# A change to a kernel

A Trainium2 kernel in Tile. Each change is traced through the code before it is run; then its result is given, and at the end why.

## The inputs

From the reference program:

~~~python
D_MODEL = 1024
BATCH = 1
SEQ = 1024
DEPTH = 1
FOX_HEADS = 8
FOX_DIM = 64
FOX_W = FOX_HEADS * FOX_DIM
DSA_HEADS = 8
DSA_DIM = 64
DSA_W = DSA_HEADS * DSA_DIM
IDX_HEADS = 8
IDX_DIM = 64
TOPK_MAX = 256
D_FF = 2816
QB = 128
ALPHA = (2.0 * DEPTH) ** 0.25
BETA = (8.0 * DEPTH) ** -0.25
LN_EPS = 1e-5
NEG_INF = -1e30
IDX_SCALE = (IDX_HEADS ** -0.5) * (IDX_DIM ** -0.5)
IN_WIDTHS = (FOX_W, FOX_W, FOX_W, FOX_HEADS,
             DSA_W, DSA_W, DSA_W, IDX_HEADS * IDX_DIM, IDX_DIM, IDX_HEADS,
             D_MODEL, D_MODEL)
IN_SCALES = (1.0, 1.0, BETA, 1.0,
             1.0, 1.0, BETA, 1.0, 1.0, 1.0,
             1.0, 1.0)
N_IN = sum(IN_WIDTHS)
kernel_name = "fox_dsa_gated_hybrid_deepnorm"
_drawn_inputs = setup_inputs
def setup_inputs(seed: int = 0) -> dict:
    key = jax.random.key(seed)
    keys = jax.random.split(key, 32)
    f32 = jnp.float32
    def nrm(k, shape, fan_in, scale=1.0):
        return jax.random.normal(k, shape, f32) * (scale * fan_in ** -0.5)
    x = jax.random.normal(keys[0], (BATCH, SEQ, D_MODEL), f32)
    in_keys = jax.random.split(keys[1], len(IN_WIDTHS))
    w_in = jnp.concatenate(
        [nrm(kk, (DEPTH, D_MODEL, w), D_MODEL, s)
         for kk, w, s in zip(in_keys, IN_WIDTHS, IN_SCALES)], axis=-1)
    b_forget = jax.random.uniform(keys[2], (DEPTH, FOX_HEADS), f32, 1.0, 6.0)
    w_branch_a = nrm(keys[3], (DEPTH, FOX_W, D_MODEL), FOX_W)
    w_branch_b = nrm(keys[4], (DEPTH, DSA_W, D_MODEL), DSA_W)
    w_out = nrm(keys[5], (DEPTH, D_MODEL, D_MODEL), D_MODEL, BETA)
    ln1_g = 1.0 + 0.02 * jax.random.normal(keys[6], (DEPTH, D_MODEL), f32)
    ln1_b = 0.02 * jax.random.normal(keys[7], (DEPTH, D_MODEL), f32)
    w_ffn_in = nrm(keys[8], (DEPTH, D_MODEL, 2 * D_FF), D_MODEL, BETA)
    w_ffn_out = nrm(keys[9], (DEPTH, D_FF, D_MODEL), D_FF, BETA)
    ln2_g = 1.0 + 0.02 * jax.random.normal(keys[10], (DEPTH, D_MODEL), f32)
    ln2_b = 0.02 * jax.random.normal(keys[11], (DEPTH, D_MODEL), f32)
    return {"x": x, "w_in": w_in, "b_forget": b_forget,
            "w_branch_a": w_branch_a, "w_branch_b": w_branch_b, "w_out": w_out,
            "ln1_g": ln1_g, "ln1_b": ln1_b,
            "w_ffn_in": w_ffn_in, "w_ffn_out": w_ffn_out,
            "ln2_g": ln2_g, "ln2_b": ln2_b}
def setup_inputs(seed=0):
    import zlib
    import numpy as np
    out = dict(_drawn_inputs(seed))
    spreads = {}
    factors = {'ln1_g': 2.732, 'ln1_b': 2.854, 'ln2_g': 2.926, 'ln2_b': 2.83}
    for name, (base, spread) in spreads.items():
        noise = np.random.default_rng([zlib.crc32(name.encode()), seed]).standard_normal(out[name].shape)
        drawn = base * np.exp(spread * noise) if base else spread * noise
        out[name] = __import__('jax').numpy.asarray(drawn.astype(out[name].dtype))
    for name, factor in factors.items():
        out[name] = (out[name] * factor).astype(out[name].dtype)
    return out
~~~

## The kernel

This version passes the check below.

~~~python
from contextlib import ExitStack
from itertools import chain
import concourse.bass as bass
import concourse.tile as tile
from concourse import mybir
from concourse._compat import with_exitstack
F32 = mybir.dt.float32
F32R = mybir.dt.float32r
BF = mybir.dt.bfloat16
I32 = mybir.dt.int32
AF = mybir.ActivationFunctionType
OP = mybir.AluOpType
AX = mybir.AxisListType
PS = bass.MemoryType.PSUM
DR = bass.MemoryType.DRAM
L = 1024
D = 1024
KT = 8
H = 8
NB = 8
FC = 22
ALPHA = 2.0 ** 0.25
LN_EPS = 1e-5
NEG = -1e30
SENT = -3e38
BIG = 2.0 ** 100
TOPK = 256
IDXT = 7
LAG = 2
W = (1, 1, 1, 1)
PW = 512
BIS = ((7, 6, 5),)
IDX_SCALE = (8 ** -0.5) * (64 ** -0.5)
NMM, NT = 2, 2
AHEAD, LASTC, HURRY = 3, 8, 100
NG = (1, 1, 2, 2, 2, 2, 2, 4)
ORDER = (3, 0, 2, 1)
PHB, PLB = 3, 3
A1 = (1, 2, 2, 2)
VD, LEAD, KSEL = 4, 5, 31
C_FQ, C_FK, C_FV, C_DQ, C_DK, C_DV, C_IQ, C_GA, C_GB, C_MISC = 0, 4, 8, 12, 16, 20, 24, 28, 36, 44
@with_exitstack
def trunk_kernel(ctx: ExitStack, tc: tile.TileContext, xT, xn, wt, wbr, wout, wfi, wfo,
                 lnp, bf, alq, alk, out):
    nc = tc.nc
    te, dve, act, pool, sp = nc.tensor, nc.vector, nc.scalar, nc.gpsimd, nc.sync
    def open_pool(name, bufs=1, **kw):
        s = ExitStack()
        p = s.enter_context(tc.tile_pool(name=name, bufs=bufs, reuse_waits="tile", **kw))
        return p, s
    cst, _c = open_pool("cst")
    ctx.enter_context(_c)
    dram, _d = open_pool("dram", space=DR)
    ctx.enter_context(_d)
    wp, _w = open_pool("wp")
    ctx.enter_context(_w)
    xm, _x = open_pool("xm")
    def f(ap):
        return ap.bitcast(F32)
    jp = wp.tile([128, 128], I32, name="jp", tag="wraw", bufs=2)
    pool.iota(jp, pattern=[[1, 128]], base=0, channel_multiplier=-1)
    identf = cst.tile([128, 128], F32, name="identf")
    dve.tensor_scalar(identf, jp, 0.0, None, op0=OP.is_equal)
    identb = cst.tile([128, 128], BF, name="identb")
    dve.tensor_copy(identb, identf)
    cmask = cst.tile([128, 128], BF, name="cmask")
    dve.tensor_scalar(cmask, jp, 0.0, NEG, op0=OP.is_gt, op1=OP.mult)
    sgn = cst.tile([128, 6, 8], F32, name="sgn")
    wab = cst.tile([128, 6, 8], F32, name="wab")
    epsb = cst.tile([128, 1], F32, name="epsb")
    dve.memset(epsb, LN_EPS)
    def load_w(src, hi=None, lo=None):
        raw = wp.tile([128, 1024], F32, name="wraw", tag="wraw", bufs=2)
        sp.dma_start(raw, src)
        if hi is None:
            hi = wp.tile([128, 1024], F32R, name="whi", tag="whi", bufs=2)
            lo = wp.tile([128, 1024], F32R, name="wlo", tag="wlo", bufs=2)
        act.activation(hi, raw, AF.Copy)
        pool.tensor_tensor(lo, raw, f(hi), op=OP.subtract)
        return hi, lo
    def mm3(ps, terms, first=True, last=True):
        n = len(terms)
        for i, (ah, al, bh, bl) in enumerate(terms):
            te.matmul(ps, ah, bh, start=(first and i == 0), stop=False)
            te.matmul(ps, al, bh, start=False, stop=False)
            te.matmul(ps, ah, bl, start=False, stop=(last and i == n - 1))
    XH, XL = [], []
    for h in range(2):
        XH.append(xm.tile([128, KT, 512], F32R, name=f"xh{h}", tag="x", bufs=4))
        XL.append(xm.tile([128, KT, 512], F32R, name=f"xl{h}", tag="x", bufs=4))
    def proj_half(ps, w, half, m=128, c0=0, n=512):
        hi, lo = w
        mm3(ps, [(hi[:, k * 128:k * 128 + m], lo[:, k * 128:k * 128 + m],
                  XH[half][:, k, c0:c0 + n], XL[half][:, k, c0:c0 + n]) for k in range(KT)])
    psA, _psA = open_pool("psA", space=PS)
    def ps_mm():
        return psA.tile([128, 512], F32, name="mm", tag="mm", bufs=NMM)
    def ps_s(nch):
        return psA.tile([128, nch, 512], F32, name="S", tag=f"S{nch}", bufs=1)
    odr = [dram.tile([4, 128, L], F32, name=f"odr{b}") for b in range(2)]
    gdr = [dram.tile([8, 128, L], F32, name=f"gdr{b}") for b in range(2)]
    fbd = dram.tile([H, 8, L], F32, name="fbd")
    ald = dram.tile([H, 2, L], F32, name="ald")
    alkd = dram.tile([2, L], F32, name="alkd")
    ydr = [dram.tile([128, D], F32, name=f"ydr{t}") for t in range(NB)]
    PAIRS = FC // 2
    abd = [[dram.tile([128, 2, 512], F32, name=f"abd{p}_{j}") for j in range(PAIRS)] for p in range(8)]
    mk, _mk = open_pool("mk")
    SM = {i: mk.tile([128, 128 * (i + 1)], F32, name=f"sm{i}") for i in range(2, 8)}
    stk, _stk = open_pool("stk")
    idx, _idx = open_pool("idx")
    def load_raw(src):
        raw = wp.tile([128, 1024], F32, name="wraw", tag="wraw", bufs=2)
        sp.dma_start(raw, src)
        return raw
    def split_w(raw, eng):
        hi = wp.tile([128, 1024], F32R, name="whi", tag="whi", bufs=2)
        lo = wp.tile([128, 1024], F32R, name="wlo", tag="wlo", bufs=2)
        act.activation(hi, raw, AF.Copy)
        eng.tensor_tensor(lo, raw, f(hi), op=OP.subtract)
        return hi, lo
    rawm = load_raw(wt[C_MISC])
    for h in range(2):
        for k in range(KT):
            xr = idx.tile([128, 512], F32, name="xr", tag=("t4", "r")[k % 2], bufs=(4, 3)[k % 2])
            sp.dma_start(xr, xT[k][:, h * 512:h * 512 + 512])
            act.activation(XH[h][:, k, :], xr, AF.Copy)
            dve.tensor_tensor(XL[h][:, k, :], xr, f(XH[h][:, k, :]), op=OP.subtract)
            if h == 0 and k == 0:
                whm, wlm = split_w(rawm, dve)
        if h == 0:
            raw0 = load_raw(wt[C_IQ])
    ik1 = idx.tile([128, L], F32R, name="ik1")
    ik2 = idx.tile([128, L], F32R, name="ik2")
    iwT = idx.tile([8, L], F32, name="iwT", tag="t4", bufs=4)
    bft = cst.tile([128, 1], F32, name="bft")
    sp.dma_start(bft[32:40], bf)
    z = idx.tile([128, L], F32, name="z", tag="t4", bufs=4)
    for h in range(2):
        s = slice(h * 512, h * 512 + 512)
        ps = ps_mm()
        proj_half(ps, (whm, wlm), h)
        act.activation(ik1[64:128, s], ps[64:128], AF.Copy)
        dve.tensor_tensor(ik2[64:128, s], ps[64:128], f(ik1[64:128, s]), op=OP.subtract)
        act.activation(iwT[0:8, s], ps[0:8], AF.Copy, scale=IDX_SCALE)
        dve.tensor_scalar(z[32:40, s], ps[32:40], bft[32:40], None, op0=OP.add)
    sp.dma_start(f(ik1[0:64]), f(ik1[64:128]))
    sp.dma_start(f(ik2[0:64]), f(ik2[64:128]))
    pw = psA.tile([128, 6, 8], F32, name="pw", tag="T", bufs=NT)
    for b in range(6):
        te.transpose(pw[:, b, :], iwT[0:8, (b + 2) * 128:(b + 3) * 128], identf[0:8, 0:8])
    act.activation(wab, pw, AF.Abs)
    act.activation(sgn, pw, AF.Sign)
    R = slice(32, 40)
    def t4(name):
        return idx.tile([128, L], F32, name=name, tag="t4", bufs=4)
    e = t4("e")
    act.activation(e[R], z[R], AF.Abs)
    act.activation(e[R], e[R], AF.Exp, scale=-1.0)
    u = t4("u")
    dve.tensor_scalar(u[R], e[R], 1.0, None, op0=OP.add)
    ln = t4("ln")
    act.activation(ln[R], u[R], AF.Ln)
    dve.scalar_tensor_tensor(e[R], u[R], 1.0, e[R], op0=OP.subtract, op1=OP.subtract)
    act.activation(u[R], ln[R], AF.Exp, scale=-1.0)
    dve.tensor_tensor(e[R], e[R], u[R], op=OP.mult)
    dve.tensor_tensor(ln[R], ln[R], e[R], op=OP.subtract)
    dve.scalar_tensor_tensor(z[R], z[R], 0.0, ln[R], op0=OP.min, op1=OP.subtract)
    one = idx.tile([128, 128], F32, name="one")
    dve.memset(one, 1.0)
    cs = e
    for b in range(NB):
        s = slice(b * 128, b * 128 + 128)
        dve.tensor_tensor_scan(cs[R, s], one[R], z[R, s], 0.0, op0=OP.mult, op1=OP.add)
    tot = cst.tile([128, NB], F32, name="tot")
    off = cst.tile([128, NB], F32, name="off")
    dve.tensor_copy(tot[R], cs[R].rearrange("p (b t) -> p b t", b=NB)[:, :, 127])
    dve.tensor_tensor_scan(off[R], one[R, :NB], tot[R], 0.0, op0=OP.mult, op1=OP.add)
    dve.tensor_tensor(off[R], off[R], tot[R], op=OP.subtract)
    dve.tensor_tensor(cs[R].rearrange("p (b t) -> p b t", b=NB),
                      cs[R].rearrange("p (b t) -> p b t", b=NB),
                      off[R][:, :, None].to_broadcast([8, NB, 128]), op=OP.add)
    rr = [idx.tile([128, L], F32R, name=f"rr{i}", tag="t4", bufs=4) for i in range(2)]
    act.activation(rr[0][R], cs[R], AF.Copy)
    dve.tensor_tensor(rr[1][R], cs[R], f(rr[0][R]), op=OP.subtract)
    sp.dma_start(fbd[:, 0, :], f(rr[0][R]))
    sp.dma_start(fbd[:, 1, :], f(rr[1][R]))
    r2 = [idx.tile([128, L], F32R, name=f"r2{i}", tag="t4", bufs=4) for i in range(2)]
    for i in range(2):
        act.activation(r2[i][R], f(rr[i][R]), AF.Copy, scale=-1.0)
        sp.dma_start(fbd[:, 6 + i, :], f(r2[i][R]))
    on = idx.tile([128, L], F32R, name="on", tag="t4", bufs=4)
    act.activation(on[R], cs[R], AF.Copy, scale=0.0, bias=1.0)
    for r in (2, 3, 4, 5):
        sp.dma_start(fbd[:, r, :], f(on[R]))
    ar = idx.tile([128, L], F32, name="ar", tag="t4", bufs=4)
    sp.dma_start(ar[0:16], alq)
    sp.dma_start(ar[32:34], alk)
    arr = idx.tile([128, L], F32R, name="arr", tag="t4", bufs=4)
    act.activation(arr[0:16], ar[0:16], AF.Copy)
    act.activation(arr[32:34], ar[32:34], AF.Copy)
    sp.dma_start(ald.rearrange("h r t -> (h r) t"), f(arr[0:16]))
    sp.dma_start(alkd, f(arr[32:34]))
    for c in range(4):
        w = split_w(raw0, pool) if c == 0 else load_w(wt[C_IQ + c])
        iq = [idx.tile([128, 768], F32R, name="iq", tag="iq", bufs=4) for _ in range(2)]
        for q, (half, c0, n, d0) in enumerate(((0, 256, 256, 0), (1, 0, 512, 256))):
            ps = ps_mm()
            proj_half(ps[:, :n], w, half, c0=c0, n=n)
            for a in range(2):
                src = ps[a * 64:a * 64 + 64, :n]
                t = iq[a][:, d0:d0 + n]
                act.activation(t[0:64], src, AF.Copy)
                dve.tensor_tensor(t[64:128], src, f(t[0:64]), op=OP.subtract)
        for a in range(2):
            h = 2 * c + a
            for i in range(2, 8):
                n = 128 * (i + 1)
                nch = 1 if n <= 512 else 2
                m = n // nch
                if nch == 1 and i == 2:
                    S = [psA.tile([128, 512], F32, name="S", tag="O", bufs=1)]
                elif i == IDXT:
                    S = [psA.tile([128, 512], F32, name="S", tag="T", bufs=NT) for _ in range(2)]
                else:
                    S = [ps_s(nch)]
                lq = iq[a][:, (i - 2) * 128:(i - 1) * 128]
                r = idx.tile([128, L], F32, name="r", tag="r", bufs=3)
                rv = r[:, :n].rearrange("p (a b) -> p a b", a=nch)
                for x in range(nch):
                    o = S[x][:, :m] if len(S) == nch == 2 else (S[0][:, x, :m] if nch == 2 or i == 3 else S[0][:, :m])
                    te.matmul(o, lq, ik1[:, x * m:x * m + m], start=True, stop=False)
                    te.matmul(o, lq, ik2[:, x * m:x * m + m], start=False, stop=True)
                    if len(S) == nch:
                        act.activation(rv[:, x], o, AF.Relu, scale=wab[:, i - 2, h:h + 1])
                if len(S) < nch:
                    act.activation(rv, S[0][:, :, :m], AF.Relu, scale=wab[:, i - 2, h:h + 1])
                if h == 0:
                    dve.tensor_scalar(SM[i], r[:, :n], sgn[:, i - 2, h:h + 1], None, op0=OP.mult)
                else:
                    dve.scalar_tensor_tensor(SM[i], r[:, :n], sgn[:, i - 2, h:h + 1], SM[i],
                                             op0=OP.mult, op1=OP.add)
    for i in range(2, 8):
        dg = SM[i][:, i * 128:]
        pool.affine_select(dg, dg, pattern=[[-1, 128]], base=0, channel_multiplier=1,
                           compare_op=OP.is_ge, fill=NEG)
    _idx.close()
    def select_by_max(i):
        for _ in range(TOPK // 8):
            m8 = mk.tile([128, 8], F32, name="m8", tag="m8", bufs=2)
            dve.max(m8, SM[i])
            dve.match_replace(SM[i], m8, SM[i], SENT)
        dve.tensor_scalar(SM[i], SM[i], SENT, -BIG, op0=OP.not_equal, op1=OP.mult)
    def select_by_bisection(blocks, tag):
        nb = len(blocks)
        def st(n, dt=I32):
            return mk.tile([128, nb], dt, name=f"{n}{tag}")
        u, mp, nt, a, u1, v1, t = (st(n) for n in ("u", "mp", "nt", "a", "u1", "v1", "t"))
        s, thr, k = (st(n, F32) for n in ("s", "thr", "k"))
        for x, i in enumerate(blocks):
            dve.memset(thr[:, x:x + 1], float(2 * TOPK - 1 - 128 * (i + 1)))
        def count(bias):
            for x, i in enumerate(blocks):
                j = at.tile([128, L], BF, name="junk", tag="junk", bufs=1)
                act.activation(j[:, :128 * (i + 1)], SM[i], AF.Sign, bias=bias(x), accum_out=s[:, x:x + 1])
            dve.tensor_tensor(a, s, thr, op=OP.is_ge)
        count(lambda x: 0.0)
        dve.tensor_scalar(u, a, 31, None, op0=OP.logical_shift_left)
        dve.tensor_scalar(mp, a, 1, None, op0=OP.subtract)
        dve.tensor_scalar(mp, mp, 0x7FFFFFFF, None, op0=OP.bitwise_and)
        for b in range(30, -1, -1):
            dve.scalar_tensor_tensor(nt, u, 1 << b, mp, op0=OP.bitwise_or, op1=OP.bitwise_xor)
            count(lambda x: f(nt)[:, x:x + 1])
            dve.scalar_tensor_tensor(u, a, b, u, op0=OP.logical_shift_left, op1=OP.bitwise_or)
        dve.tensor_scalar(u1, u, 0xFFFF, None, op0=OP.bitwise_and)
        dve.tensor_scalar(u1, u1, 1, None, op0=OP.add)
        dve.tensor_scalar(t, u, 16, None, op0=OP.logical_shift_right)
        dve.tensor_scalar(v1, u1, 16, None, op0=OP.logical_shift_right)
        dve.tensor_tensor(t, t, v1, op=OP.add)
        dve.tensor_scalar(u1, u1, 0xFFFF, None, op0=OP.bitwise_and)
        dve.scalar_tensor_tensor(u1, t, 16, u1, op0=OP.logical_shift_left, op1=OP.bitwise_or)
        dve.tensor_scalar(mp, mp, -0x80000000, None, op0=OP.bitwise_xor)
        dve.tensor_tensor(v1, u1, mp, op=OP.bitwise_xor)
        for x, i in enumerate(blocks):
            j = at.tile([128, L], BF, name="junk", tag="junk", bufs=1)
            dve.tensor_scalar(j[:, :128 * (i + 1)], SM[i], f(v1)[:, x:x + 1], 0.0, op0=OP.is_ge, op1=OP.add,
                              accum_out=s[:, x:x + 1])
        dve.tensor_scalar(a, s, float(TOPK), None, op0=OP.is_ge)
        dve.tensor_scalar(a, a, 31, 31, op0=OP.logical_shift_left, op1=OP.arith_shift_right)
        dve.tensor_tensor(v1, u, u1, op=OP.bitwise_xor)
        dve.tensor_tensor(v1, v1, a, op=OP.bitwise_and)
        dve.tensor_tensor(v1, v1, u, op=OP.bitwise_xor)
        dve.tensor_tensor(v1, v1, mp, op=OP.bitwise_xor)
        dve.tensor_scalar(t, v1, 0x7FFFFFFF, None, op0=OP.bitwise_and)
        dve.tensor_scalar(k, f(t), 2.0 ** -126, None, op0=OP.is_ge)
        dve.tensor_tensor(k, k, f(v1), op=OP.mult)
        for x, i in enumerate(blocks):
            S, ki, ci = SM[i], k[:, x:x + 1], s[:, x:x + 1]
            j = at.tile([128, L], BF, name="junk", tag="junk", bufs=1)
            dve.tensor_scalar(j[:, :128 * (i + 1)], S, ki, 0.0, op0=OP.is_gt, op1=OP.add, accum_out=ci)
            dve.tensor_scalar(ci, ci, -1.0, float(TOPK), op0=OP.mult, op1=OP.add)
            for c in range(0, 128 * (i + 1), 512):
                m = min(512, 128 * (i + 1) - c)
                Sc = S[:, c:c + m]
                e = at.tile([128, 512], BF, name="e", tag="e")[:, :m]
                cum = at.tile([128, 512], F32, name="cum", tag="cum")[:, :m]
                dve.tensor_scalar(e, Sc, ki, None, op0=OP.is_equal)
                dve.tensor_tensor_scan(cum, e, e, 0.0, op0=OP.add, op1=OP.max)
                dve.scalar_tensor_tensor(e, cum, ci, e, op0=OP.is_le, op1=OP.mult)
                if c + m < 128 * (i + 1):
                    dve.tensor_tensor(ci, ci, cum[:, m - 1:m], op=OP.subtract)
                dve.scalar_tensor_tensor(Sc, Sc, ki, e, op0=OP.is_gt, op1=OP.add)
                dve.tensor_scalar(Sc, Sc, BIG, BIG, op0=OP.mult, op1=OP.subtract)
    at, _at = open_pool("at")
    def proj_steps(ps, w, half):
        hi, lo = w
        for k in range(KT):
            mm3(ps, [(hi[:, k * 128:k * 128 + 128], lo[:, k * 128:k * 128 + 128],
                      XH[half][:, k], XL[half][:, k])], k == 0, k == KT - 1)
            yield
    def gate(br, c):
        w = load_w(wt[(C_GA, C_GB)[br] + c])
        for h in range(2):
            ps = ps_mm()
            yield from proj_steps(ps, w, h)
            g = at.tile([128, 512], F32, name="g", tag="g", bufs=2)
            act.activation(g, ps, AF.Tanh, scale=0.5)
            sp.dma_start(gdr[br][c, :, h * 512:h * 512 + 512], g)
    def project(br, pr, made):
        qc, kc, vc = ((C_FQ, C_FK, C_FV), (C_DQ, C_DK, C_DV))[br]
        T = [[stk.tile([128, L], F32R, name=nm, tag=nm, bufs=3) for nm in ("Q1", "K1", "Q2", "K2")]
             for _ in range(2)]
        w = load_w(wt[qc + pr])
        for h in range(2):
            s = slice(h * 512, h * 512 + 512)
            ps = ps_mm()
            yield from proj_steps(ps, w, h)
            for a in range(2):
                Q1 = T[a][0]
                src = ps[a * 64:a * 64 + 64]
                act.activation(Q1[0:64, s], src, AF.Copy, scale=0.125)
                dve.scalar_tensor_tensor(Q1[64:128, s], src, 0.125, f(Q1[0:64, s]),
                                         op0=OP.mult, op1=OP.subtract)
        w = load_w(wt[kc + pr])
        for h in range(2):
            s = slice(h * 512, h * 512 + 512)
            ps = ps_mm()
            yield from proj_steps(ps, w, h)
            for a in range(2):
                K1, K2 = T[a][1], T[a][3]
                src = ps[a * 64:a * 64 + 64]
                act.activation(K1[0:64, s], src, AF.Copy)
                dve.tensor_tensor(K2[0:64, s], src, f(K1[0:64, s]), op=OP.subtract)
        for a in range(2):
            hd = 2 * pr + a
            Q1, K1, Q2, K2 = T[a]
            sp.dma_start(f(Q2[0:64]), f(Q1[0:64]))
            sp.dma_start(f(K1[64:128]), f(K1[0:64]))
            if br == 0:
                sp.dma_start(f(Q2[64:68]), fbd[hd, 0:4])
                sp.dma_start(f(K2[64:68]), fbd[hd, 4:8])
            else:
                sp.dma_start(f(Q2[64:66]), ald[hd])
                sp.dma_start(f(K2[64:66]), alkd)
        V = [at.tile([128, NB, 128], F32R, name="V", tag="V", bufs=3) for _ in range(2)]
        made += [t + [v] for t, v in zip(T, V)]
        w = load_w(wt[vc + pr])
        vT = []
        def turn_v(h):
            tv = ps_mm().rearrange("p (t c) -> p t c", t=4)
            for t in range(4):
                te.transpose(tv[:, t, :], vT[h][:, t * 128:t * 128 + 128], identf)
            for a in range(2):
                src = tv[:, :, a * 64:a * 64 + 64]
                hv = V[a][:, h * 4:h * 4 + 4, 0:64]
                act.activation(hv, src, AF.Copy)
                dve.tensor_tensor(V[a][:, h * 4:h * 4 + 4, 64:128], src, f(hv), op=OP.subtract)
        for h in range(2):
            ps = ps_mm()
            for k, _ in enumerate(proj_steps(ps, w, h)):
                if h and k == VD:
                    turn_v(0)
                yield
            vT.append(at.tile([128, 512], F32, name="vT", tag="g", bufs=2))
            act.activation(vT[h], ps, AF.Copy)
        late.append(lambda: turn_v(1))
    def weigh(br, G, P, Q1, K1, Q2, K2):
        nb = 4 if br == 0 else 2
        if True:
            for i in (2 * G, 2 * G + 1):
                n = 128 * (i + 1)
                nn = max(n, 256)
                nch = 1 if n <= 512 else 2
                m = nn // nch
                S = ps_s(nch)
                qs = slice(i * 128, i * 128 + 128)
                diag = br == 0 or i < 2
                d0 = i * 128 - (nch - 1) * m
                for x in range(nch):
                    ks = slice(x * m, x * m + m)
                    te.matmul(S[:, x, :m], Q1[:, qs], K1[:, ks], start=True, stop=False)
                    if diag and x == nch - 1:
                        te.matmul(S[:, x, d0:d0 + 128], identb, cmask, start=False, stop=False)
                    te.matmul(S[:, x, :m], Q2[:64 + nb, qs], K2[:64 + nb, ks], start=False, stop=True)
                m = n // nch
                Sv = S[:, :nch, :m]
                p = at.tile([128, L], F32, name="p", tag="p", bufs=4)[:, :n]
                pv = p.rearrange("p (a b) -> p a b", a=nch)
                st = at.tile([128, 4], F32, name="st", tag="st", bufs=6)
                if diag:
                    dve.tensor_reduce(st[:, 1:2], Sv, axis=AX.XY, op=OP.max, negate=True)
                    act.activation(pv, Sv, AF.Exp, bias=st[:, 1:2], accum_out=st[:, 2:3])
                else:
                    dve.tensor_tensor_reduce(pv, Sv, SM[i].rearrange("p (a b) -> p a b", a=nch), 1.0, SENT,
                                             op0=OP.add, op1=OP.max, accum_out=st[:, 0:1])
                    dve.tensor_scalar(st[:, 1:2], st[:, 0:1], -1.0, None, op0=OP.mult)
                    act.activation(p, p, AF.Exp, bias=st[:, 1:2], accum_out=st[:, 2:3])
                dve.reciprocal(st[:, 3:4], st[:, 2:3])
                for c in range(0, n, PW):
                    pc = p[:, c:min(n, c + PW)]
                    pool.tensor_scalar(pc, pc, st[:, 3:4], 1.0, op0=OP.mult, op1=OP.mult)
                P.append(p)
                yield
    def average(br, hd, G, P, V):
        if True:
            O = psA.tile([128, 256], F32, name="O", tag="O", bufs=1)
            def turn(y):
                T = psA.tile([128, 512], F32, name="T", tag="T", bufs=NT)
                ph = at.tile([128, 512], F32R, name="ph", tag="ph", bufs=PHB)
                pl = at.tile([128, 512], F32R, name="pl", tag="pl", bufs=PLB)
                last = y == G
                blocks = [(1, 0, 0), (2, 0, 1), (3, 1, 1)] if last else \
                    [(0, 0, 0), (1, 0, 1), (2, 1, 0), (3, 1, 1)]
                if last:
                    blocks = [(2, 0, 0), (3, 0, 1), (1, 1, 1)]
                    c = 128
                    pool.memset(f(ph[:, 0:128]), 0.0)
                    pool.memset(f(pl[:, 0:128]), 0.0)
                else:
                    c = 0
                for s, jj, qq in blocks:
                    j = 2 * y + jj
                    te.transpose(T[:, s * 128:s * 128 + 128], P[qq][:, j * 128:j * 128 + 128], identf)
                act.activation(ph[:, c:], T[:, c:], AF.Copy)
                dve.tensor_tensor(pl[:, c:], T[:, c:], f(ph[:, c:]), op=OP.subtract)
                return last, ph, pl
            def gather(y, last, ph, pl):
                for jj in range(2):
                    j = 2 * y + jj
                    r0 = ((1 - jj) if last else jj) * 256
                    te.matmul(O, V[:, j, :], ph[:, r0:r0 + 256], start=(j == 0), stop=False)
                    te.matmul(O, V[:, j, :], pl[:, r0:r0 + 256], start=False, stop=(last and jj == 1))
            ready = []
            for y in range(G + 1):
                ready.append(turn(y))
                yield
                if len(ready) > LAG:
                    gather(y - LAG, *ready.pop(0))
                    if y < G or ready:
                        yield
            while ready:
                gather(G + 1 - len(ready), *ready.pop(0))
                if ready:
                    yield
            o = at.tile([64, 256], F32, name="o", tag="o", bufs=3)
            act.activation(o, O[64:128], AF.Copy)
            dve.tensor_tensor(o, O[0:64], o, op=OP.add)
            r0 = (hd % 2) * 64
            sp.dma_start(odr[br][hd // 2, r0:r0 + 64, G * 256:G * 256 + 256], o)
            yield
    gates = [gate(br, c) for br in range(2) for c in range(8)]
    units = [[] for _ in range(8)]
    late = []
    def filler():
        count = 0
        for n in range(8):
            for g in [gates.pop(0) for _ in range(NG[n])] + \
                    ([project(*divmod(n + 1, 4), units[n + 1])] if n < 7 else []):
                for _ in g:
                    count += 1
                    if late and count >= VD:
                        late.pop()()
                    yield
                count = 0
        while late:
            late.pop()()
    total = [16 * g + (48 if n < 7 else 0) for n, g in enumerate(NG)]
    done = [0]
    def fill(work, upto):
        while done[0] < upto:
            done[0] += 1
            next(work, None)
    def scores(k, P):
        n, a, G = todo[k]
        return weigh(n // 4, G, P, *units[n][a][:4])
    todo = [(n, a, G) for n in range(8) for a in range(2) for G in ORDER]
    order = tc.manual_schedule(engines={te.engine})
    order.__enter__()
    for _ in project(0, 0, units[0]):
        pass
    work = filler()
    P = []
    for _ in scores(0, P):
        fill(work, done[0] + LEAD)
    lead = done[0]
    for k, (n, a, G) in enumerate(todo):
        Pn = []
        ahead = scores(k + 1, Pn) if k < 63 else iter(())
        back = average(n // 4, 2 * (n % 4) + a, G, P, units[n][a][4])
        nb = 2 * (G + 1)
        slots = [back] * nb
        slots.insert(A1[G], ahead)
        slots.insert(0, ahead)
        if k == KSEL:
            for blocks in BIS:
                select_by_bisection(blocks, blocks[0])
            for i in range(2, 8):
                if not any(i in blocks for blocks in BIS):
                    select_by_max(i)
        at0 = done[0]
        part = sum(W[g] for _, _, g in todo[8 * n:k + 1])
        goal = sum(total[:n]) + total[n] * part // (2 * sum(W)) + lead * (64 - k) // 64
        for x, g in enumerate(slots):
            next(g, None)
            fill(work, at0 + (goal - at0) * (x + 1) // len(slots))
        for g in (ahead, back):
            for _ in g:
                pass
        P = Pn
    for _ in work:
        pass
    order.__exit__(None, None, None)
    _at.close()
    _psA.close()
    psB, _psB = open_pool("psB", space=PS)
    def ps_b():
        return psB.tile([128, 512], F32, name="ob", tag="ob", bufs=4)
    _stk.close()
    _mk.close()
    bp, _bp = open_pool("bp")
    wo, _wo = open_pool("wo", side="right")
    WOH, WOL = [], []
    for k in range(KT):
        WOH.append(wo.tile([128, D], F32R, name=f"woh{k}"))
        WOL.append(wo.tile([128, D], F32R, name=f"wol{k}"))
    def load_raw_b(src, shape):
        raw = bp.tile(shape, F32, name="braw", tag="braw", bufs=2)
        sp.dma_start(raw, src)
        return raw
    def load_o(o, br, s):
        for k in range(0, 4, 2):
            raw = load_raw_b(odr[br][k:k + 2, :, s].rearrange("k p t -> p k t"), [128, 2, 512])
            act.activation(o[:, 0, k:k + 2], raw, AF.Copy)
            dve.tensor_tensor(o[:, 1, k:k + 2], raw, f(o[:, 0, k:k + 2]), op=OP.subtract)
    def load_wb(br, c2):
        raw = load_raw(wbr[br, c2])
        wh, wl = (wp.tile([128, 1024], F32R, name=n, tag=n, bufs=2) for n in ("whi", "wlo"))
        act.activation(wh, raw, AF.Copy)
        pool.tensor_tensor(wl[:, 0:512], raw[:, 0:512], f(wh[:, 0:512]), op=OP.subtract)
        dve.tensor_tensor(wl[:, 512:1024], raw[:, 512:1024], f(wh[:, 512:1024]), op=OP.subtract)
        return wh, wl
    MH, ML, WB = [None] * 2, [None] * 2, [None] * 2
    for h in (1, 0):
        s = slice(h * 512, h * 512 + 512)
        if h:
            O = [xm.tile([128, 2, 4, 512], F32R, name=f"oh{br}", tag="x", bufs=4) for br in range(2)]
        else:
            O = [bp.tile([128, 2, 4, 512], F32R, name=f"ol{br}") for br in range(2)]
        MH[h] = xm.tile([128, KT, 512], F32R, name=f"mh{h}", tag="x", bufs=4)
        ML[h] = xm.tile([128, KT, 512], F32R, name=f"ml{h}", tag="x", bufs=4)
        load_o(O[0], 0, s)
        load_o(O[1], 1, s)
        for c2 in (range(4) if h else range(3, -1, -1)):
            m = []
            for br in range(2):
                if h or c2 < 3:
                    with tc.high_priority(offset=HURRY):
                        WB[br] = load_wb(br, c2)
                wh, wl = WB[br]
                for x in range(2):
                    c = 2 * c2 + x
                    g = bp.tile([128, 512], F32, name="g", tag="g", bufs=7)
                    sp.dma_start(g, gdr[br][c, :, s])
                    ps = ps_b()
                    mm3(ps, [(wh[:, b0:b0 + 128], wl[:, b0:b0 + 128], O[br][:, 0, k], O[br][:, 1, k])
                             for k, b0 in enumerate(range(x * 512, x * 512 + 512, 128))])
                    dve.scalar_tensor_tensor(g, g, 1.0, ps, op0=OP.add, op1=OP.mult)
                    m.append(g)
                    if br:
                        dve.tensor_tensor(g, g, m[x], op=OP.add)
                        act.activation(MH[h][:, c], g, AF.Copy, scale=0.5)
                        dve.scalar_tensor_tensor(ML[h][:, c], g, 0.5, f(MH[h][:, c]),
                                                 op0=OP.mult, op1=OP.subtract)
            k = c2 + 4 * (1 - h)
            raw = load_raw_b(wout[k * 128:k * 128 + 128], [128, 1024])
            act.activation(WOH[k], raw, AF.Copy)
            pool.tensor_tensor(WOL[k], raw, f(WOH[k]), op=OP.subtract)
    _bp.close()
    order = tc.manual_schedule(engines={te.engine})
    order.__enter__()
    fin, _fin = open_pool("fin")
    TOK = [(t + 4) % NB for t in range(NB)]
    Y = [fin.tile([128, D], F32, name=f"y{t}") for t in range(NB)]
    for t in range(NB):
        sp.dma_start(Y[t], xn[TOK[t] * 128:TOK[t] * 128 + 128])
    def ln_vec(pool_, i):
        v = pool_.tile([128, D], F32, name=f"ln{i}")
        sp.dma_start(v, lnp[i:i + 1].to_broadcast([128, D]))
        return v
    def add_half(y, ns, ps, bs, n):
        dve.scalar_tensor_tensor(y[:, ns], y[:, ns], ALPHA, ps, op0=OP.mult, op1=OP.add)
        dve.bn_stats(bs[:, n, :], y[:, ns])
    def layer_norm(pool_, y, bs, g, b, spread=False):
        mv = pool_.tile([128, 6], F32, name="mv", tag="mv", bufs=2)
        dve.bn_aggr(mv[:, 0:2], bs)
        act.activation(mv[:, 2:3], mv[:, 1:2], AF.Sqrt, bias=epsb)
        dve.reciprocal(mv[:, 3:4], mv[:, 2:3])
        dve.tensor_scalar(mv[:, 4:5], mv[:, 1:2], LN_EPS, mv[:, 3:4], op0=OP.add, op1=OP.mult)
        dve.scalar_tensor_tensor(mv[:, 5:6], mv[:, 4:5], -0.5, mv[:, 3:4], op0=OP.mult, op1=OP.mult)
        dve.scalar_tensor_tensor(mv[:, 4:5], mv[:, 5:6], 1.5, mv[:, 3:4], op0=OP.add, op1=OP.mult)
        for n in range(2):
            ns = slice(n * 512, n * 512 + 512)
            dve.scalar_tensor_tensor(y[:, ns], y[:, ns], mv[:, 0:1], g[:, ns], op0=OP.subtract, op1=OP.mult)
            if spread:
                act.activation(y[:, ns], y[:, ns], AF.Copy, scale=mv[:, 4:5])
                pool.tensor_tensor(y[:, ns], y[:, ns], b[:, ns], op=OP.add)
            else:
                dve.scalar_tensor_tensor(y[:, ns], y[:, ns], mv[:, 4:5], b[:, ns], op0=OP.mult, op1=OP.add)
            yield ns
    def turn(src, h, l):
        tp = psB.tile([128, 4, 128], F32, name="tp", tag="tp", bufs=4)
        for k in range(4):
            te.transpose(tp[:, k, :], src[:, k * 128:k * 128 + 128], identf)
        act.activation(h, tp, AF.Copy)
        dve.tensor_tensor(l, tp, f(h), op=OP.subtract)
    x0h = xm.tile([128, KT, 512], F32R, name="x0h", tag="x", bufs=4)
    x0l = xm.tile([128, KT, 512], F32R, name="x0l", tag="x", bufs=4)
    x1h = xm.tile([128, KT, 512], F32R, name="x1h", tag="x", bufs=4)
    x1l = xm.tile([128, KT, 512], F32R, name="x1l", tag="x", bufs=4)
    B11, B21 = ((x0h[:, q * 4:q * 4 + 4], x0l[:, q * 4:q * 4 + 4]) for q in range(2))
    B22, T1 = ((x1h[:, q * 4:q * 4 + 4], x1l[:, q * 4:q * 4 + 4]) for q in range(2))
    def first_half(t):
        s = slice(t * 128, t * 128 + 128)
        for q, (h, l) in enumerate((B11, B21)):
            turn(Y[t][:, q * 512:q * 512 + 512], h[:, :, s], l[:, :, s])
    def sums(t, eng):
        a, b = slice(0, 512), slice(512, 1024)
        y, z = Y[t], Y[t + 4]
        r = fin.tile([128, 512], F32, name="r2", tag="r2", bufs=4)
        eng.tensor_tensor(y[:, a], z[:, a], y[:, a], op=OP.subtract)
        eng.tensor_tensor(r, z[:, b], y[:, a], op=OP.subtract)
        eng.tensor_tensor(z[:, a], z[:, b], z[:, a], op=OP.subtract)
        eng.tensor_tensor(y[:, b], y[:, b], r, op=OP.subtract)
        return [(r, T2), (z[:, a], T3), (y[:, a], T1), (z[:, b], B22), (y[:, b], T4)]
    g1, b1 = ln_vec(fin, 0), ln_vec(fin, 1)
    T2, T3, T4 = [], [], []
    made = []
    for t in range(NB):
        half, c0 = divmod(TOK[t] * 128, 512)
        bs = fin.tile([128, 2, 6], F32, name="bs", tag="bs", bufs=2)
        for n in range(2):
            ns = slice(n * 512, n * 512 + 512)
            ps = ps_b()
            mm3(ps, [(MH[half][:, k, c0:c0 + 128], ML[half][:, k, c0:c0 + 128],
                      WOH[k][:, ns], WOL[k][:, ns]) for k in range(KT)])
            add_half(Y[t], ns, ps, bs, n)
        for _ in layer_norm(fin, Y[t], bs, g1, b1):
            pass
        sp.dma_start(ydr[t], Y[t])
        if t >= 4:
            first_half(t - 4)
            made.append(sums(t - 4, pool if t < 7 else dve))
    _wo.close()
    ffr, _ffr = open_pool("ffr", side="right")
    for T, n in ((T2, "t2"), (T3, "t3"), (T4, "t4")):
        T += [ffr.tile([128, 4, 512], F32R, name=f"{n}{x}") for x in "hl"]
    turns = [(src, [v[:, :, t * 128:t * 128 + 128] for v in T]) for t, m in enumerate(made) for src, T in m]
    def some_turns(n):
        for src, (h, l) in turns[:n]:
            turn(src, h, l)
        del turns[:n]
    ring = [(wp, "whi", 2), (wp, "wlo", 2), (wp, "whi", 2), (wp, "wlo", 2)] + [(ffr, "ws", 2)] * 2
    def slot():
        at_ = ring.pop(0)
        ring.append(at_)
        return at_[0].tile([128, 2, 512], F32R, name="w", tag=at_[1], bufs=at_[2])
    def split(s, raw):
        act.activation(s[:, 0], raw, AF.Copy)
        pool.tensor_tensor(s[:, 1], raw, f(s[:, 0]), op=OP.subtract)
    def product(ps, w, x, first=True, last=True):
        mm3(ps, [(w[:, 0, k * 128:k * 128 + 128], w[:, 1, k * 128:k * 128 + 128], x[0][:, k], x[1][:, k])
                 for k in range(4)], first, last)
    def c11(bank, w, between=None):
        ps = bank()
        product(ps, w[0], B11)
        u = ffr.tile([128, 2, 512], F32, name="u", tag="u", bufs=AHEAD)
        act.activation(u[:, 0], ps, AF.Copy)
        if between:
            between()
        ps = bank()
        product(ps, w[1], B21)
        dve.tensor_tensor(u[:, 1], ps, u[:, 0], op=OP.add)
        act.activation(u[:, 1], u[:, 1], AF.Silu)
        return u
    ahead = []
    some_turns(4)
    for c in range(AHEAD):
        raw = load_raw(wfi[c])
        w = [slot(), slot()]
        split(w[0], raw[:, 0:512])
        split(w[1], raw[:, 512:1024])
        ahead.append(c11(ps_b, w, lambda: some_turns(4)))
        some_turns(4)
    _fin.close()
    _psB.close()
    psC, _psC = open_pool("psC", space=PS)
    def ps_c():
        return psC.tile([128, 512], F32, name="pb", tag="pb", bufs=8)
    ffl, _ffl = open_pool("ffl")
    ring[0:0] = [(ffl, "wt0", 1)]
    ring += [(ffl, f"wt{k}", 1) for k in range(1, 4)]
    for c in range(FC):
        g = load_raw(wfi[c])
        up = ffl.tile([128, 1024], F32, name="wup", tag="wup", bufs=2)
        sp.dma_start(up, wfi[FC + c])
        g1_, g2_, u1_, u2_ = g[:, 0:512], g[:, 512:1024], up[:, 0:512], up[:, 512:1024]
        new = c >= len(ahead)
        a11, a12 = (slot(), slot()) if new else (None, None)
        s2, s3, s1, s4, a22 = (slot() for _ in range(5))
        r1, r2, r3, r4 = (ffl.tile([128, 512], F32, name="ss", tag="ss", bufs=4) for _ in range(4))
        dve.tensor_tensor(r1, u1_, u2_, op=OP.add)
        dve.tensor_tensor(r2, r1, g1_, op=OP.subtract)
        dve.tensor_tensor(r3, g1_, u1_, op=OP.subtract)
        dve.tensor_tensor(r4, g2_, r2, op=OP.subtract)
        if new:
            split(a11, g1_)
            split(a12, g2_)
        split(s2, r2)
        split(s3, r3)
        split(s1, r1)
        split(s4, r4)
        split(a22, u2_)
        u = c11(ps_c, (a11, a12)) if new else ahead[c]
        h = ffl.tile([128, 2, 512], F32, name="h", tag="h", bufs=3)
        U, sg, h0, h1 = u[:, 0], u[:, 1], h[:, 0], h[:, 1]
        def add(to, w, x, *more):
            ps = ps_c()
            product(ps, w, x)
            for o, i in ((to, to), *more) if to is not None else more:
                dve.tensor_tensor(o, ps, i, op=OP.add)
        add(U, s2, T2)
        add(None, s3, T3, (h0, U))
        add(None, s1, T1, (h1, h0), (U, U))
        add(U, s4, B22)
        act.activation(U, U, AF.Silu)
        add(h0, a22, T4)
        dve.tensor_tensor(h1, h1, U, op=OP.mult)
        dve.tensor_tensor(h0, h0, sg, op=OP.mult)
        j, x = divmod(c, 2)
        cols = slice(x * 256, x * 256 + 256)
        wb = ffl.tile([128, 4, 256], F32, name="wb", tag="wb", bufs=1)
        for y in range(2):
            rows = wfo[(2 * j + y) * 128:(2 * j + y + 1) * 128]
            sp.dma_start(wb[:, 2 * y:2 * y + 2], rows.rearrange("p (a n) -> p a n", a=2)[:, :, cols])
        b11, b12, b21, b22 = (wb[:, y] for y in range(4))
        dve.tensor_tensor(b11, b12, b11, op=OP.subtract)
        dve.tensor_tensor(b12, b22, b12, op=OP.subtract)
        dve.tensor_tensor(b22, b22, b11, op=OP.subtract)
        dve.tensor_tensor(b21, b21, b22, op=OP.subtract)
        for p, b in ((5, b11), (7, b12), (6, b22), (4, b21)):
            sp.dma_start(abd[p][j][:, 1, cols], b)
        if x == 0:
            even, even_u = h, U
            continue
        a11, a21, a12, a22 = even[:, 0], even[:, 1], h0, h1
        for p, a in ((1, a11), (2, a12), (4, a22)):
            sp.dma_start(abd[p][j][:, 0], a)
        q2, q3, q4 = U, sg, even_u
        dve.tensor_tensor(q3, a11, a21, op=OP.subtract)
        dve.tensor_tensor(a21, a21, a22, op=OP.add)
        dve.tensor_tensor(q2, a21, a11, op=OP.subtract)
        dve.tensor_tensor(q4, a12, q2, op=OP.subtract)
        for p, a in ((7, q3), (5, a21), (6, q2), (3, q4)):
            sp.dma_start(abd[p][j][:, 0], a)
    _ffl.close()
    _ffr.close()
    _psC.close()
    fe, _fe = open_pool("fe")
    fy, _fy = open_pool("fy", side="right")
    psD, _psD = open_pool("psD", space=PS)
    fring = []
    def prepare(p, j):
        k = len(fring)
        fring.append(None)
        if k % 2 == 0:
            big = xm.tile([128, 2, 4, 512], F32R, name="fs", tag="x", bufs=4) if k // 2 % 6 < 4 else \
                fe.tile([128, 2, 4, 512], F32R, name="fs", tag="fs", bufs=2)
            fring[k] = big
        s = fring[k - k % 2][:, k % 2]
        if 2 <= k < 6:
            raw = f(wp.tile([128, 1024], F32R, name="w", tag=("whi", "wlo")[k % 2], bufs=2))
        elif k < 7 or k % 3 == 0:
            raw = wp.tile([128, 1024], F32, name="wraw", tag="wraw", bufs=2)
        else:
            raw = fe.tile([128, 1024], F32, name="fraw", tag="fraw", bufs=4)
        if p > 3:
            sp.dma_start(raw, abd[p][j].rearrange("p a n -> p (a n)"))
        else:
            r0, c0 = (2 * j + (p > 1)) * 128, (p > 2) * 512
            sp.dma_start(raw[:, 512:1024], wfo[r0:r0 + 128, c0:c0 + 512])
            sp.dma_start(raw[:, 0:512], abd[p][j][:, 0])
        act.activation(s[:, 0:2].rearrange("p a n -> p (a n)"), raw, AF.Copy)
        dve.tensor_tensor(s[:, 2], raw[:, 0:512], f(s[:, 0]), op=OP.subtract)
        pool.tensor_tensor(s[:, 3], raw[:, 512:1024], f(s[:, 1]), op=OP.subtract)
        return s[:, 0], s[:, 2], s[:, 1], s[:, 3]
    def step(acc, t, tiles, j):
        s = slice(t * 128, t * 128 + 128)
        mm3(acc[t], [(ah[:, s], al[:, s], bh, bl) for ah, al, bh, bl in tiles], j == 0, j + len(tiles) == PAIRS)
    us = [fy.tile([128, 512], F32, name=f"us{t}") for t in range(4)]
    bss = [fy.tile([128, 2, 6], F32, name=f"bs{t}") for t in range(NB)]
    yt, V2 = [], []
    ha, hb = slice(0, 512), slice(512, 1024)
    def scaled(o, i):
        dve.scalar_tensor_tensor(o, o, ALPHA, i, op0=OP.mult, op1=OP.add)
    def plus(o, ps, a=None):
        dve.tensor_tensor(o, ps, o if a is None else a, op=OP.add)
    def closing(p, t, ps):
        y, z = (yt + [None] * NB)[t:t + 5:4]
        u, bs, bz = us[t], bss[t], bss[t + 4]
        if p == 1:
            act.activation(u, ps, AF.Copy)
        elif p == 2:
            scaled(y[:, ha], ps)
            plus(y[:, ha], u)
            dve.bn_stats(bs[:, 0, :], y[:, ha])
        elif p == 6:
            plus(u, ps)
            scaled(z[:, ha], u)
        elif p == 5:
            v = fy.tile([128, 512], F32, name="v", tag="v", bufs=2)
            plus(v, ps, u)
            scaled(y[:, hb], v)
            scaled(z[:, hb], v)
        elif p == 3:
            plus(y[:, hb], ps)
            dve.bn_stats(bs[:, 1, :], y[:, hb])
            for ns in layer_norm(fy, y, bs, *V2, True):
                sp.dma_start(out[TOK[t] * 128:TOK[t] * 128 + 128, ns], y[:, ns])
        elif p == 7:
            plus(z[:, hb], ps)
            dve.bn_stats(bz[:, 1, :], z[:, hb])
            plus(z[:, ha], ps)
        else:
            plus(z[:, ha], ps)
            dve.bn_stats(bz[:, 0, :], z[:, ha])
            for ns in layer_norm(fy, z, bz, *V2, t < 2):
                sp.dma_start(out[t * 128:t * 128 + 128, ns], z[:, ns])
    for p in (1, 2, 6, 5, 3, 7, 4):
        acc = [psD.tile([128, 512], F32, name="acc", tag="acc", bufs=8) for _ in range(4)]
        tiles = []
        for j in range(PAIRS):
            if j == 8 and p in (2, 6):
                for t in range(4):
                    yt.append(fy.tile([128, D], F32, name=f"y{len(yt)}"))
                    sp.dma_start(yt[-1], ydr[len(yt) - 1])
            elif j == 4 and p == 5:
                V2.extend((ln_vec(fy, 2), ln_vec(fy, 3)))
            if p == 1 and j < 6:
                with tc.high_priority(offset=HURRY):
                    tiles.append(prepare(p, j))
            else:
                tiles.append(prepare(p, j))
            if p != 4 or j < PAIRS - LASTC:
                for t in range(4):
                    step(acc, t, tiles[j:], j)
        for t in range(4):
            if p == 4:
                step(acc, t, tiles[PAIRS - LASTC:], PAIRS - LASTC)
            closing(p, t, acc[t])
    order.__exit__(None, None, None)
    _psD.close()
    _fe.close()
    _x.close()
    _fy.close()
def _layout(i):
    import numpy as np
    def chunks(w):
        k, n = w.shape
        return w.reshape(k // 128, 128, n // 128, 128).transpose(2, 1, 0, 3)
    x = np.asarray(i["x"])[0]
    w = np.asarray(i["w_in"])[0]
    misc = np.zeros((1024, 128), w.dtype)
    misc[:, 0:8] = w[:, 3656:3664]
    misc[:, 32:40] = w[:, 1536:1544]
    misc[:, 64:128] = w[:, 3592:3656]
    tr = np.concatenate([w[:, 0:1536], w[:, 1544:3080], w[:, 3080:3592], w[:, 3664:5712], misc], axis=1)
    wt = chunks(tr).reshape(-1, 128, 1024)
    wbr = np.stack([chunks(np.asarray(i[n])[0]) for n in ("w_branch_a", "w_branch_b")])
    wbr = wbr.reshape(2, 4, 2, 128, 512).transpose(0, 1, 3, 2, 4).reshape(2, 4, 128, 1024)
    wfi = chunks(np.asarray(i["w_ffn_in"])[0]).reshape(-1, 128, 1024)
    lnp = np.stack([np.asarray(i[n])[0] for n in ("ln1_g", "ln1_b", "ln2_g", "ln2_b")])
    t = np.arange(1024, dtype=np.float32)
    alq = np.zeros((16, 1024), np.float32)
    for h in range(8):
        alq[2 * h] = -(2.0 ** -(h + 1)) * t
        alq[2 * h + 1] = 2.0 ** -(h + 1)
    alk = np.stack([np.ones(1024, np.float32), t])
    return {"xT": x.T, "xn": x, "wt": wt, "wbr": wbr, "wout": np.asarray(i["w_out"])[0],
            "wfi": wfi, "wfo": np.asarray(i["w_ffn_out"])[0], "lnp": lnp,
            "bf": np.asarray(i["b_forget"]).reshape(8, 1), "alq": alq, "alk": alk}
def kernel(**inputs):
    import numpy as _np
    import concourse.bacc as _bacc
    import concourse.tile as _tile
    from concourse import mybir as _mybir
    from concourse.bass_utils import run_bass_kernel_spmd as _run
    nc = _bacc.Bacc("TRN2", target_bir_lowering=False, num_devices=1)
    arrays, args = {}, {}
    for name, a in _layout(inputs).items():
        a = _np.ascontiguousarray(a)
        arrays[f"in_{name}_dram"] = a
        args[name] = nc.dram_tensor(f"in_{name}_dram", a.shape, _mybir.dt.from_np(a.dtype),
                                    kind="ExternalInput").ap()
    args["xT"] = args["xT"].rearrange("(k p) t -> k p t", p=128)
    o = nc.dram_tensor("out_0_dram", (1024, 1024), _mybir.dt.float32, kind="ExternalOutput").ap()
    with _tile.TileContext(nc) as tc:
        trunk_kernel(tc, **args, out=o)
    r = _run(nc, [arrays], core_ids=[0])
    return r.results[0]["out_0_dram"].reshape(1, 1024, 1024)
~~~

## The check

Each version is built for the chip and then run in the instruction-level simulator with its race detector on. The run must end, and the outputs must be finite and agree with the reference within bounds. A version can fail by a data race, a semaphore race, a deadlock, NaN or inf, wrong values, a read of memory that it has not written, or a refusal by the build. The simulator fills memory that was never written with NaN and refuses most reads of bytes that still belong to an earlier tile. Tile gives a tile its slot at its first write; tiles of one tag take their slots in the order in which the code first writes them, while other ready work may be reordered; a deadlock over slots is found when the kernel is built.

## Change 1, to the kernel above

~~~diff
--- before.py
+++ after.py
@@ -33,7 +33,7 @@
 IDX_SCALE = (8 ** -0.5) * (64 ** -0.5)
 NMM, NT = 2, 2
 AHEAD, LASTC, HURRY = 3, 8, 100
-NG = (1, 1, 2, 2, 2, 2, 2, 4)
+NG = (0, 1, 2, 2, 2, 2, 2, 4)
 ORDER = (3, 0, 2, 1)
 PHB, PLB = 3, 3
 A1 = (1, 2, 2, 2)
@@ -201,6 +201,21 @@
     act.activation(arr[32:34], ar[32:34], AF.Copy)
     sp.dma_start(ald.rearrange("h r t -> (h r) t"), f(arr[0:16]))
     sp.dma_start(alkd, f(arr[32:34]))
+    def proj_steps(ps, w, half):
+        hi, lo = w
+        for k in range(KT):
+            mm3(ps, [(hi[:, k * 128:k * 128 + 128], lo[:, k * 128:k * 128 + 128],
+                      XH[half][:, k], XL[half][:, k])], k == 0, k == KT - 1)
+            yield
+    def gate(br, c, tile):
+        w = load_w(wt[(C_GA, C_GB)[br] + c])
+        for h in range(2):
+            ps = ps_mm()
+            yield from proj_steps(ps, w, h)
+            g = tile()
+            act.activation(g, ps, AF.Tanh, scale=0.5)
+            sp.dma_start(gdr[br][c, :, h * 512:h * 512 + 512], g)
+    first = gate(0, 0, lambda: idx.tile([128, L], F32, name="r", tag="r", bufs=3)[:, :512])
     for c in range(4):
         w = split_w(raw0, pool) if c == 0 else load_w(wt[C_IQ + c])
         iq = [idx.tile([128, 768], F32R, name="iq", tag="iq", bufs=4) for _ in range(2)]
@@ -240,6 +255,8 @@
                 else:
                     dve.scalar_tensor_tensor(SM[i], r[:, :n], sgn[:, i - 2, h:h + 1], SM[i],
                                              op0=OP.mult, op1=OP.add)
+                if c < 2 and (a or i > 3):
+                    next(first, None)
     for i in range(2, 8):
         dg = SM[i][:, i * 128:]
         pool.affine_select(dg, dg, pattern=[[-1, 128]], base=0, channel_multiplier=1,
@@ -312,20 +329,6 @@
                 dve.scalar_tensor_tensor(Sc, Sc, ki, e, op0=OP.is_gt, op1=OP.add)
                 dve.tensor_scalar(Sc, Sc, BIG, BIG, op0=OP.mult, op1=OP.subtract)
     at, _at = open_pool("at")
-    def proj_steps(ps, w, half):
-        hi, lo = w
-        for k in range(KT):
-            mm3(ps, [(hi[:, k * 128:k * 128 + 128], lo[:, k * 128:k * 128 + 128],
-                      XH[half][:, k], XL[half][:, k])], k == 0, k == KT - 1)
-            yield
-    def gate(br, c):
-        w = load_w(wt[(C_GA, C_GB)[br] + c])
-        for h in range(2):
-            ps = ps_mm()
-            yield from proj_steps(ps, w, h)
-            g = at.tile([128, 512], F32, name="g", tag="g", bufs=2)
-            act.activation(g, ps, AF.Tanh, scale=0.5)
-            sp.dma_start(gdr[br][c, :, h * 512:h * 512 + 512], g)
     def project(br, pr, made):
         qc, kc, vc = ((C_FQ, C_FK, C_FV), (C_DQ, C_DK, C_DV))[br]
         T = [[stk.tile([128, L], F32R, name=nm, tag=nm, bufs=3) for nm in ("Q1", "K1", "Q2", "K2")]
@@ -468,7 +471,10 @@
             r0 = (hd % 2) * 64
             sp.dma_start(odr[br][hd // 2, r0:r0 + 64, G * 256:G * 256 + 256], o)
             yield
-    gates = [gate(br, c) for br in range(2) for c in range(8)]
+    for _ in first:
+        pass
+    gates = [gate(br, c, lambda: at.tile([128, 512], F32, name="g", tag="g", bufs=2))
+             for br in range(2) for c in range(8)][1:]
     units = [[] for _ in range(8)]
     late = []
     def filler():
~~~

### Trace

**Step 1. Hunks.**
- `NG` goes from `(1, 1, 2, …)` to `(0, 1, 2, …)`. It feeds `filler` and `total`, so it sets how many filler steps precede each `project`.
- `proj_steps` and `gate` move up into the `idx` phase, and `gate` takes a `tile` callable. `first` is gate (0, 0), writing into tag `r` (3 slots). It also uses `wraw`, `whi`, `wlo` (2 each) and PSUM tag `mm` (`NMM` = 2).
- `next(first, None)` is added in the index-score loop.
- The old definitions are removed.
- `for _ in first` is added, and `gates` becomes a list cut by `[1:]`.

**Step 2. How far does `first` run before `_idx.close()`?** `if c < 2 and (a or i > 3)` gives 4 calls for a=0 and 6 for a=1, so 10 per c and 20 in all. The gate yields 16 times. Calls 1–8 are half 0. Call 9 does the Tanh, the store and half 1's k=0. Call 10 is k=1. Calls 11–16 are k=2..7. Call 17 (c=1, a=1, i=4) does the last Tanh and store and ends the generator. The later `for _ in first` therefore does nothing, and the `idx` lambda is never called on a closed pool.

**Step 3. Does the early gate starve `mm` or the weights?** While c=1 projects q=0 and q=1, half 1 of the gate holds one `mm` bank with k=0,1 added. The other bank can serve q=0 and then q=1, since each is read by plain Copy and subtract into `iq`. This region lies before `manual_schedule`, so the gate's remaining matmuls are also free to move ahead when ready. Weights: `whi` goes misc, c=0, gate, c=1, c=2. The gate's pair is in use until call 16, which precedes c=2's load in the code. Two slots suffice.

**Step 4. Are tag `r` and the accumulation sound?** The gate's tile is declared `[128, L]`, like the other `r` tiles, and only `[:, :512]` is written and stored. The last reader is the DMA to `gdr[0][0]`. The half-1 group sits in its own PSUM tile, hence its own bank, so another group's `start=True` cannot clear its bits; the Trainium skill's PSUM page gives the zero region as one bank. No fault arises here.

**Step 5. Do names and counts agree?** `sum(NG)` is now 15, and `gates[1:]` holds 15 entries beginning with (0, 1). `project` still finds `proj_steps` in the enclosing scope. The parameter `tile` shadows the module only inside `gate`. These close.

**Step 6. What does `NG[0] = 0` do to `filler`?** For n=0 its list was gate(0,0) followed by `project(0,1)`. Now `project(0,1)` comes first, so every step of it arrives 16 filler steps earlier. Two resources are tight: `stk` tags with `bufs=3`, and `mm` with 2.

`project` makes two heads' worth of `Q1`. Unit 0 takes two of the three `Q1` slots. Unit 1's a=0 takes the third. Unit 1's a=1 needs the slot of unit 0's head a=0. That `Q1` is read by `te.matmul(S[:, x, :m], Q1[:, qs], …)` for todo entries k=0..3 (`ORDER` has four G for a=0). The slot returns only after the matmuls of `scores(3)`.

**Step 7. Filler steps of `project(0,1)`, numbered from 1.**
- #1–#8: Q half 0 into `mm` tile A.
- #4: `late` pops `turn_v(1)` of unit 0, `mm` tile B, which ACT and DVE drain into `V`.
- #9: the Copy and subtract from A into `Q1` of a=0 and a=1, then half 1 begins in tile C (B's slot).
- #17: the same reads from C, then the K load and the first K matmul, in tile D.

A is not free until its a=1 half is copied to unit 1's second `Q1`, and that copy has no slot until `scores(3)` is done. C has the same a=1 read. So D, the next `mm` tile, can get neither bank before `scores(3)`.

**Step 8. Where is #17 relative to `scores(3)` in TensorE order?** `order = tc.manual_schedule(engines={te.engine})` holds TensorE to code order. `scores(0)` for G=3 yields twice, each followed by `fill(work, done[0] + LEAD)`, so done = 10 and lead = 10. With `total[0]` = 16·0 + 48 = 48:
- k=0: goal = 48·1//8 + 10·64//64 = 16, so steps #11–#16.
- k=1: goal = 48·2//8 + 10·63//64 = 12 + 9 = 21. G=0 gives nb=2 and slots `[ahead, back, ahead, back]`. The targets are 16 + 5(x+1)//4 = 17, 18, 19, 21.

Thus #17 is issued at k=1, x=0, after only the first block of `scores(2)`. `scores(3)` is made as `ahead` in iteration k=2, wholly later on TensorE.

**Step 9. Does the cycle close?** D's first matmul waits for bank A or C. A and C wait for the ACT and DVE writes to unit 1's second `Q1`. Those writes wait for unit 0's first `Q1`. Its release waits for `scores(3)` matmuls, which stand behind D's matmul on TensorE. Reordering ACT or DVE cannot help, because the missing link is a TensorE instruction held in code order.

**Step 10. Is the arithmetic consistent with the earlier version?** There `total[0]` = 64 and the project's counterparts of #9 and #17 are #25 and #33. The goals are 18, 25 and 33 for k=0,1,2. In k=2 (G=2) the slots are `[ahead, back, back, ahead, back, back, back, back]` with targets 26..33, so #33 comes at x=7 while `scores(3)` finishes emitting at x=3. Tile D then follows `scores(3)`, and no cycle exists. The removed 16 steps are exactly what kept the order.

**Step 11. Remaining places.** `late` still pops at #4, before the first `average`, so `V` is written in time. Later units keep their gates ahead of `project`; their pacing is moot once n=0 stalls.

**Step 12. Weighing.** The moved gate itself looks sound in slots, names and lifetimes. The pacing change makes a slot cycle between `mm`, `Q1` and TensorE's fixed order, and it does not depend on timing. The forecast is a deadlock over slots, found when the kernel is built.

Verdict before the run: it deadlocks (chance of passing: 4 in 100).

### Result

The version deadlocked.

~~~text
DeadlockException: Deadlock detected!
Tile Q1_1352 (needed by I-1411, InstActivation from kernel.py::344) is waiting for a slot of tag 'Q1' (without tag= or offset=, a tile's tag is its name) of pool 'stk' (bufs=3); all of that tag's slots are held by Q1_1120, Q1_1124, Q1_1348.
Tile mm_1539 (needed by I-1540, InstMatmult from kernel.py::84) is waiting for a slot of tag 'mm' (without tag= or offset=, a tile's tag is its name) of pool 'psA' (bufs=2); all of that tag's slots are held by mm_1362, mm_1413.
Tile whi_2009 (needed by I-2011, InstActivation from kernel.py::78) is waiting for a slot of tag 'whi' (without tag= or offset=, a tile's tag is its name) of pool 'wp' (bufs=2); all of that tag's slots are held by whi_1535, whi_1764.
Tile Q2_1354 (needed by I-1758, InstDMACopy from kernel.py::363) is waiting for a slot of tag 'Q2' (without tag= or offset=, a tile's tag is its name) of pool 'stk' (bufs=3); all of that tag's slots are held by Q2_1122, Q2_1126, Q2_1350.
Tile wraw_2421 (needed by I-2422, InstDMACopy from kernel.py::74) is waiting for a slot of tag 'wraw' (without tag= or offset=, a tile's tag is its name) of pool 'wp' (bufs=2); all of that tag's slots are held by wraw_2007, wraw_2247.
If the tiles on a line above must be live at the same time, raise bufs= for their tag or give some of them another tag.
  line 932, in kernel: with _tile.TileContext(nc) as tc:
~~~

## Trying a fix

Steps 6 to 9 found this cycle: `Q1_1352` is unit 1's second `Q1`, `mm_1362` and `mm_1413` are banks A and C, and `mm_1539` is D. The line `NG = (0, …)` set it off. Unit 0 needs one gate before `project`; the last entry must give one up.

~~~diff
--- before.py
+++ after.py
@@ -34,5 +34,5 @@
 NMM, NT = 2, 2
 AHEAD, LASTC, HURRY = 3, 8, 100
-NG = (0, 1, 2, 2, 2, 2, 2, 4)
+NG = (1, 1, 2, 2, 2, 2, 2, 3)
 ORDER = (3, 0, 2, 1)
 PHB, PLB = 3, 3
~~~

Gate (0, 1) again puts 16 filler steps before `project(0,1)`, so bank D follows `scores(3)` as in the passing kernel. Every goal for n=0 to 6 is the old one. `NG` sums to 15, matching `gates[1:]`, and unit 7 has no project to be moved. The remaining risk is a fault of the moved gate that the deadlock hid; slots and generator calls speak against one. Chance of passing: 92 in 100.

The patched version passed the check.

The run bears out that `NG`, and not the moved gate, blocked the build, and that the moved gate holds in the check. The patch edits two entries of `NG`, so the run does not separate them; steps 6 to 9 single out the first. The patched version was not run on a chip. The patch cures the fault and keeps the early gate. It gives up one gate's 16 filler steps beside unit 7. "The last entry must give one up" is too strong: some later entry must, since `gates` holds 15. Lowering `NG[2]` to 1 is another place, untested here.

## Why change 1 failed

A tile gets its slot only after the last use of that slot's old tile. If that use runs on an engine held in code order, it must not stand behind an instruction that waits for the slot, directly or, as here with the `mm` banks, through other tiles. `manual_schedule(engines={te.engine})` fixes TensorE's order. Before the change the leading gate of `filler` kept the key projection behind both blocks of `scores(3)`.

On a chip. The build stops while the instructions are being ordered, so no program exists and nothing reaches a chip.

The trace in hindsight. The forecast of change 1 was right. Steps 6 to 9 decided it, and the message names the holders that steps 6 and 7 predicted. The recount confirms the goals of steps 8 and 10 and the 15 gates. The findings of steps 2 to 4 that the early gate is sound were not tested by the first result, since the build stopped. The patched version keeps that gate unchanged and passes, which bears them out for the check.

To carry over. When a change adds, removes or moves work in a paced stream under a manually ordered engine, recompute at which step each later tile asks for its slot. Then check that the instruction on that engine which frees the slot, directly or through other tiles, comes earlier in its order than every instruction that waits for it.
